# A change to a kernel

A Trainium2 kernel in raw Bass. Each change is traced through the code before it is run; then its result is given, and at the end why.

## The inputs

From the reference program:

~~~python
D_MODEL = 1024
BATCH = 1
SEQ = 256
DEPTH = 2
D_MIX = D_MODEL
GLA_HEADS = 4
GLA_DV = D_MIX // 2 // GLA_HEADS
GLA_DK = GLA_DV // 2
GLA_RANK = 16
GLA_GATE_NORM = 16.0
HG_HEADS = 4
HG_DK = 128
HG_DV = D_MIX // 2 // HG_HEADS
CHUNK = 64
D_FF_DENSE = 2816
N_EXPERTS = 8
TOP_K = 2
D_FF_EXPERT = 3584
PLE_DIM = 256
EPS = 1e-6
HEAD_EPS = 1e-5
F_MIN = 1e-6
GLA_QK = GLA_HEADS * GLA_DK
GLA_V = GLA_HEADS * GLA_DV
HG_K = HG_HEADS * HG_DK
HG_V = HG_HEADS * HG_DV
IN_SPLIT_SIZES = (GLA_QK, GLA_QK, GLA_V, GLA_V, GLA_RANK, GLA_RANK,
                  HG_K, HG_K, HG_K, HG_V, HG_V)
D_IN_PROJ = sum(IN_SPLIT_SIZES)
kernel_name = "hybrid_gla_hgrn2_moe_bidir_encoder"
_drawn_inputs = setup_inputs
def setup_inputs(seed: int = 0) -> dict:
    key = jax.random.key(seed)
    ks = jax.random.split(key, 24)
    f32 = jnp.float32
    def nrm(k, shape, fan_in):
        return jax.random.normal(k, shape, f32) * (fan_in ** -0.5)
    def gain(k, shape):
        return 1.0 + 0.05 * jax.random.normal(k, shape, f32)
    n_dense = (DEPTH + 1) // 2
    n_moe = DEPTH // 2
    return {
        "x": jax.random.normal(ks[0], (BATCH, SEQ, D_MODEL), f32),
        "p": jax.random.normal(ks[1], (DEPTH, BATCH, SEQ, PLE_DIM), f32),
        "w_in": nrm(ks[2], (DEPTH, D_MODEL, D_IN_PROJ), D_MODEL),
        "gla_wg2": nrm(ks[3], (DEPTH, 2, GLA_RANK, GLA_QK), GLA_RANK),
        "gla_bg": 0.1 * jax.random.normal(ks[4], (DEPTH, 2, GLA_QK), f32),
        "hg_lb_logits": jax.random.normal(ks[5], (DEPTH, 2, HG_K), f32),
        "gla_onorm": gain(ks[6], (DEPTH, GLA_DV)),
        "hg_onorm": gain(ks[7], (DEPTH, HG_DV)),
        "w_out": nrm(ks[8], (DEPTH, D_MIX, D_MODEL), D_MIX),
        "norm_mix": gain(ks[9], (DEPTH, D_MODEL)),
        "norm_ffn": gain(ks[10], (DEPTH, D_MODEL)),
        "w_dense_gate": nrm(ks[11], (n_dense, D_MODEL, D_FF_DENSE), D_MODEL),
        "w_dense_up": nrm(ks[12], (n_dense, D_MODEL, D_FF_DENSE), D_MODEL),
        "w_dense_down": nrm(ks[13], (n_dense, D_FF_DENSE, D_MODEL), D_FF_DENSE),
        "w_router": nrm(ks[14], (n_moe, D_MODEL, N_EXPERTS), D_MODEL),
        "w_exp_gate": nrm(ks[15], (n_moe, N_EXPERTS, D_MODEL, D_FF_EXPERT), D_MODEL),
        "w_exp_up": nrm(ks[16], (n_moe, N_EXPERTS, D_MODEL, D_FF_EXPERT), D_MODEL),
        "w_exp_down": nrm(ks[17], (n_moe, N_EXPERTS, D_FF_EXPERT, D_MODEL), D_FF_EXPERT),
        "w_ple_proj": nrm(ks[18], (DEPTH, PLE_DIM, D_MODEL), PLE_DIM),
        "w_ple_gate": nrm(ks[19], (DEPTH, D_MODEL, D_MODEL), D_MODEL),
        "norm_ple": gain(ks[20], (DEPTH, D_MODEL)),
        "norm_final": gain(ks[21], (D_MODEL,)),
    }
def setup_inputs(seed=0):
    import zlib
    import numpy as np
    out = dict(_drawn_inputs(seed))
    spreads = {}
    factors = {}
    for name, (base, spread) in spreads.items():
        noise = np.random.default_rng([zlib.crc32(name.encode()), seed]).standard_normal(out[name].shape)
        drawn = base * np.exp(spread * noise) if base else spread * noise
        out[name] = __import__('jax').numpy.asarray(drawn.astype(out[name].dtype))
    for name, factor in factors.items():
        out[name] = (out[name] * factor).astype(out[name].dtype)
    return out
~~~

## The kernel

This version passes the check below. Parts that the changes do not touch are left out, as marked.

~~~python
from contextlib import ExitStack
import concourse.bass as bass
import numpy as np
from concourse import mybir
F32 = mybir.dt.float32
BF16 = mybir.dt.bfloat16
F32R = mybir.dt.float32r
I32 = mybir.dt.int32
U32 = mybir.dt.uint32
ACT = mybir.ActivationFunctionType
ALU = mybir.AluOpType
P = 128
D = 1024
T = 256
NT = T // P
KD = D // P
DEPTH = 2
EPS, HEAD_EPS, F_MIN = 1e-6, 1e-5, 1e-6
LN_F_MIN = -13.815510557964274
CHUNK = 64
# ... lines 21 to 24 left out
FG = 256
RING = 6
SLOT = 2048
SPLIT_RING = 3
SUB = 8
SUB_SCALE = 2.0 ** -14
LEVELS = (8, 16, 32)
# ... lines 32 to 39 left out
O_MASK = 0
# ... lines 41 to 44 left out
O_RST = O_ONE + P
NCONST = O_RST + T
HEADS = [[(u, 64 * hh, 64, 2 * u + hh) for hh in range(2)] for u in range(2)] + \
        [[(u, 0, P, 4 + u - 2)] for u in range(2, 6)]
PAIRS = [[(hd, t) for hd in heads for t in range(NT)] for heads in HEADS]
GROUPS_OF = [2 * len(p) for p in PAIRS]
NGROUP = sum(GROUPS_OF)
GROUP0 = [sum(GROUPS_OF[:u]) for u in range(6)]
# ... lines 53 to 69 left out
    for L in range(DEPTH):
# ... lines 71 to 84 left out
    for n, (name, engine) in enumerate(order):
# ... lines 86 to 88 left out
def trunk_kernel(nc, x, p, w_in, gla_wg2, gla_bg, hg_lb_logits, gla_onorm, hg_onorm, w_out, norm_mix,
# ... lines 90 to 92 left out
    with ctx:
        def sb(name, shape, dt=F32):
            return ctx.enter_context(nc.sbuf_tensor(name, shape, dt))
        def sem(name):
            return ctx.enter_context(nc.semaphore(name))
        def shared(first, second):
            places = []
            for tiles in (first, second):
                with ExitStack() as scope:
                    places.append([scope.enter_context(nc.sbuf_tensor(name, shape, dt)) for name, shape, dt in tiles])
            size = max(sum(4 * int(np.prod(shape[1:])) for _, shape, _ in tiles) for tiles in (first, second))
            ctx.enter_context(nc.sbuf_tensor("place_of_" + first[0][0], [P, size // 4], F32))
            return places
# ... lines 106 to 116 stand in the diff
            [("SG", [P, 2, 512], F32), ("HS", [P, 2, 512], F32), ("HH", [P, 2, 512], F32R),
             ("HL", [P, 2, 512], F32R), ("VH", [P, KD, CAP], F32R), ("VL", [P, KD, CAP], F32R),
             ("YH", [P, D], F32R), ("YL", [P, D], F32R), ("PICK", [P, NT, CAP], F32), ("PICKT", [P, T], F32R)])
        NF = G[:, 0, 0:4, :].rearrange("p a b -> p (a b)")
        CST = sb("CST", [P, NCONST])
        RV = sb("RV", [NROW, P])
        RC = sb("RC", [P, NROW])
        LB = sb("LB", [P, 4, 8])
        LBX = sb("LBX", [P, 6, 8])
        TOT = sb("TOT", [P, 2, 6, 4])
        EF = sb("EF", [P, 2, 6, 4])
        WG2 = sb("WG2", [2 * RANK, DEPTH, 2, T])
        GLT = sb("GLT", [2 * RANK, T])
        PIN = sb("PIN", [P, DEPTH, NT, PLE])
        PH = sb("PH", [P, 2, T], F32R)
        PL = sb("PL", [P, 2, T], F32R)
# ... lines 133 to 136 left out
        HST = sb("HST", [P, 3, 16])
        ZB = sb("ZB", [1, 512], BF16)
        RT = sb("RT", [P, 24, 16])
# ... lines 140 to 145 left out
        psum = [ctx.enter_context(nc.psum_tensor(f"bank{i}", [P, 512], F32)) for i in range(8)]
# ... lines 147 to 152 left out
        reset = CST[:, O_RST:O_RST + T]
# ... lines 154 to 156 left out
        high_ready = sem("high_ready")
        split_ready = sem("split_ready")
# ... lines 159 to 162 left out
        slot_full = [sem(f"slot_full{i}") for i in range(RING)]
# ... lines 164 to 174 left out
        forget_ready = sem("forget_ready")
        logf_ready = sem("logf_ready")
        softplus_step = sem("softplus_step")
        sums_ready = sem("sums_ready")
        edge_ready = sem("edge_ready")
        diff_ready = sem("diff_ready")
        exp_ready = sem("exp_ready")
        diag_ready = sem("diag_ready")
        decayed_ready = sem("decayed_ready")
        score_full = sem("score_full")
        masked = sem("masked")
        summed = sem("summed")
        av_done = sem("av_done")
        osq = sem("head_squares")
# ... lines 189 to 224 left out
        assert ND % 2 == 1 and NG % 2 == 0 and (3 * NG) % RING == 0
        UNITS = []
        for L in range(DEPTH):
            UNITS += [("in", L, part, piece) for part, piece, form, _ in PROJ if form != "decay"]
# ... lines 229 to 233 left out
                UNITS += [("dd", ND - 1), ("pp", L)] + [("pg", L, n) for n in range(4)]
        U0 = {u: n for n, u in enumerate(UNITS)}
        UE = len(UNITS)
        TAIL = [("pp", 1)] + [("pg", 1, n) for n in range(4)]
        NSMALL = 9 + 3 * DEPTH
# ... lines 239 to 250 stand in the diff
            sp.dma_start(h[:, :, :], x[0].rearrange("(t p) d -> p t d", p=P)).then_inc(x_in, 16)
            small = [
                (CST[:, :], consts),
                (RV[C_MIX:C_MIX + 16, :], norm_mix.rearrange("l (k p) -> (l k) p", p=P)),
                (RV[C_FFN:C_FFN + 16, :], norm_ffn.rearrange("l (k p) -> (l k) p", p=P)),
# ... lines 256 to 270 left out
            def load(n, src, further=0):
                if not isinstance(further, int) or n + further >= RING:
                    sp.wait_ge(split_ready, further + n - RING + 1)
                dst = ring[:, n % RING, :].rearrange("p (k n) -> p k n", k=src.shape[1])
                sp.dma_start(dst, src).then_inc(slot_full[n % RING], 16)
# ... lines 276 to 325 left out
            sp.dma_start(out[0].rearrange("(t p) d -> p t d", p=P), hn[:, :, :]).then_inc(out_done, 16)
# ... lines 327 to 336 left out
        def data(eng, name):
            _, engine, n = number[name]
            eng.wait_ge(emptied[engine], n)
        @block.tensor
        def _(pe):
            mm = nc.tensor.matmul
            def split(n, further=0):
                pe.wait_ge(split_ready, n + 1 + further)
# ... lines 345 to 378 left out
            nc.tensor.transpose(psum[7][:, 0:NROW], RV[:, :], ident[0:NROW, 0:NROW]).then_inc(filled, 1)
# ... lines 380 to 400 left out
            def scan(L):
                data(pe, ("hfb", 1, L))
                data(pe, ("hv", 1, L))
                waiting = []
                def scores(g, ins):
                    n = L * NGROUP + g
# ... lines 407 to 409 left out
                    for keys, k_ap, q_ap in ins:
                        last = mm(psum[4 + n % 4][keys, c * P:(c + 1) * P], k_ap, q_ap, start=True, stop=True)
                        c += keys.stop == P
                    last.then_inc(score_full, 1)
                def weighted(g, sources, head, t, first, final):
                    n = L * NGROUP + g
                    if g % 2:
# ... lines 417 to 445 stand in the diff
                            if len(waiting) > 2:
                                weighted(*waiting.pop(0))
                for w in waiting:
                    weighted(*w)
            def mix_out(L):
                pe.wait_ge(y_ready, L + 1)
                turn_tokens(("yT", L), 4)
                for n in range(4):
                    tokens(psum[n], cols(split(U0[("out", L, n)])), (XH, XL)).then_inc(filled, 1)
            def dense():
                for n in range(4):
                    data(pe, ("mix", 0, n))
                for b in range(4):
                    mm(psum[b][:, :], ZB[0:1, 0:P], ZB[0:1, :], start=True, stop=False, skip_group_check=True)
                first = U0[("dg", 0)]
                def gate_up(half, n, further, free):
                    for c in range(2):
                        if free is not None:
                            pe.wait_ge((silu_ready, hs_ready)[c], free)
                        columns(psum[4 + c + 2 * half], cols(split(n + c, further))).then_inc(gu_full[c], 1)
# ... lines 466 to 486 left out
            def route():
# ... lines 488 to 503 left out
                mm(bank[:, 16:24], ones, m[:, 8:16], start=False, stop=True).then_inc(filled, 1)
# ... lines 505 to 512 left out
            def job(j):
# ... lines 514 to 519 left out
                def gate_or_up(f, half, which, n, on, wait):
# ... lines 521 to 527 left out
                def turn(f, half, wait):
# ... lines 529 to 544 left out
                def step(f, half, n, on, wait, turn_wait=True, first=False):
                    gate_or_up(f, half, 0, n, on, wait)
                    turn(f - 1, 1 - half, turn_wait)
                    gate_or_up(f, half, 1, n + 1, on, wait)
# ... lines 549 to 555 left out
                step(1, 1, UE + 2, further, False, turn_wait=False, first=True)
                step(2, 0, UE + 5, further, True, turn_wait=False)
# ... lines 558 to 568 left out
                for t in range(NT):
                    for c in range(2):
                        bank, place = psum[4 + 2 * t + c][:, :], PICKT[:, t * P:(t + 1) * P]
                        mm(bank, place, YH[:, c * 512:(c + 1) * 512], start=True, stop=False)
                        mm(bank, place, YL[:, c * 512:(c + 1) * 512], start=False, stop=True).then_inc(scat_full, 1)
            def ple(L, base, further):
# ... lines 575 to 579 left out
                for n in range(4):
                    tokens(psum[n], w, (PH, PL), 2, slice(n * FG, (n + 1) * FG)).then_inc(filled, 1)
                for n in range(4):
                    tokens(psum[4 + n], cols(split(base + 1 + n, further)), (XH, XL)).then_inc(filled, 1)
            for L in range(DEPTH):
# ... lines 585 to 589 left out
                if L == 0:
                    dense()
                    ple(0, U0[("pp", 0)], 0)
# ... lines 593 to 600 left out
        def both_ways(t, offset, m, step):
            return part_of(t, offset, [[step + m, 2], [2 * m, T // (2 * m)], [1, m]])
        @block.scalar
        def _(act):
            fn = nc.scalar.activation
            def take(name, bank):
                act.wait_ge(filled, number[name][0])
# ... lines 608 to 614 stand in the diff
            def scaled_high(name, first_bank, column):
                for b in range(4):
                    bank = take(name + (b,), first_bank + b)
                    for c in range(2):
                        col = column(2 * b + c)
                        last = fn(XH[:, 2 * b + c, :], bank[:, c * T:(c + 1) * T], ACT.Copy, scale=RC[:, col:col + 1])
                    last.then_inc(xh_ready, 1)
            for n in range(SPLIT_RING):
                high(n)
            act.wait_ge(lb_shifted, 1)
            fn(LBX[:, 3:5, :], LBX[:, 1:3, :], ACT.Exp).then_inc(lb_exp, 1)
            fn(WRH[:, :, :], WR[:, :, :], ACT.Copy).then_inc(router_high, 1)
            def norm(r):
                if r == 0:
                    act.wait_ge(x_in, 16)
                else:
                    act.wait_ge(h_ready, r)
                for t in range(NT):
                    fn(hn[:, t, :], h[:, t, :], ACT.Square, accum_out=STAT[:, 0, r, t:t + 1]).then_inc(squares, 1)
# ... lines 634 to 645 stand in the diff
                    if engine == "a":
                        bank = take((part, piece, L), PROJ_BANK[part, piece])
                        two = bank[:, :].rearrange("p (a n) -> p a n", a=2)
                        if form == "tok":
                            c = piece * FG + (512 if part == "hr" else 0)
                            fn(SR[:, :, c:c + FG], two, ACT.Silu).then_inc(emptied["a"], 1)
                        elif part == "hq":
                            fn(Q[:, 2 + 2 * piece:4 + 2 * piece, :], two, ACT.Silu).then_inc(emptied["a"], 1)
                        else:
                            d, u = (0 if part == "hff" else 1), 2 + 2 * piece
                            fn(G[:, d, u:u + 2, :], two, ACT.Sigmoid)
# ... lines 657 to 692 stand in the diff
                high(last_unit + 2)
                scaled_high(("yT", L), 4, lambda k: (C_GON if k < 4 else C_HON) + L)
                high(last_unit + 3)
                for n in range(4):
                    follow(("out", L, n))
            def dense():
                first = U0[("dg", 0)]
                def step(f, half, turns, wait):
                    n = first + 3 * (f if isinstance(f, int) else 2 - half) + 2
# ... lines 702 to 704 left out
                    fn(SG[:, half, :], psum[4 + 2 * half][:, :], ACT.Silu).then_inc(silu_ready, 1)
# ... lines 706 to 714 left out
                    fn(HH[:, half, :], HS[:, half, :], ACT.Copy).then_inc(hh_ready, 1)
# ... lines 716 to 726 left out
            def gather_high(j):
                for b in range(2):
                    act.wait_ge(gather_full, 2 * j + b + 1)
                    for k in range(4 * b, 4 * b + 4):
                        c = C_FFN + KD + k
                        last = fn(VH[:, k, :], psum[2 + b][:, (k % 4) * P:(k % 4 + 1) * P], ACT.Copy,
                                  scale=RC[:, c:c + 1])
                    last.then_inc(vh_ready, 1)
            def job(j):
                base, jt = NG * j, 3 * NG // RING * j
                def silu(f, half, wait):
# ... lines 738 to 740 left out
                    fn(SG[:, half, 0:FG], psum[4 + 2 * half][:, 0:FG], ACT.Silu).then_inc(e_silu, 1)
                def turned(f, half, wait):
# ... lines 743 to 745 left out
                    fn(HH[:, half, 0:FG], psum[2 + half][:, 0:FG], ACT.Copy).then_inc(e_hh, 1)
                def step(f, half, n, turns, wait, turned_wait):
                    silu(f, half, wait)
                    turned(f - 1, 1 - half, turned_wait)
# ... lines 750 to 755 left out
                fn(PICKT[:, :], psum[2][:, 0:T], ACT.Copy).then_inc(pickT_ready, 1)
# ... lines 757 to 774 left out
                for c in range(2):
                    fn(YH[:, c * 512:(c + 1) * 512], psum[c][:, :], ACT.Copy).then_inc(yh_ready, 1)
                gather_high(j + 1)
                high(UE + 3 * NG + 2, jt)
            def ple(L, base, turns):
                fn(PH[:, :, :], take(("pT", L), 7)[:, :].rearrange("p (a n) -> p a n", a=2),
                   ACT.Copy).then_inc(xh_ready, 1)
# ... lines 782 to 784 left out
                for n in range(4):
# ... lines 786 to 788 left out
                    fn(SG[:, n % 2, :], bank[:, :], ACT.Sigmoid).then_inc(emptied["a"], 1)
                    if L == 0 or n < 1:
                        high(base + SPLIT_RING + 1 + n, turns)
            for L in range(DEPTH):
# ... lines 793 to 800 left out
                else:
                    for t in range(NT):
                        act.wait_ge(rt_shift, t + 1)
                        fn(RT[:, 2, t * 8:(t + 1) * 8], RT[:, 1, t * 8:(t + 1) * 8], ACT.Exp,
                           accum_out=RT[:, 3, t:t + 1]).then_inc(rt_exp, 1)
# ... lines 806 to 810 left out
                    further = 3 * NG // RING * nj
                norm(3 * L + 2)
                ple(L, U0[("pp", 0)] if L == 0 else UE, further)
            norm(6)
        @block.gpsimd
# ... lines 816 to 841 stand in the diff
            tt, ts, stt = nc.vector.tensor_tensor, nc.vector.tensor_scalar, nc.vector.scalar_tensor_tensor
            steps = [0]
            def link(ins):
                steps[0] += 1
                ins.then_inc(dve_step, 1)
                dve.wait_ge(dve_step, steps[0])
            def take(name, bank):
                dve.wait_ge(filled, number[name][0])
                return psum[bank]
# ... lines 851 to 857 stand in the diff
            nc.vector.memset(JC[:, :, :], 0.0)
            link(nc.vector.memset(EF[:, :, :, :], 1.0))
            for n in range(SPLIT_RING):
                low(n)
            nc.vector.tensor_copy(RC[:, :], take("rows", 7)[:, 0:NROW]).then_inc(emptied["v"], 1)
            data(dve, "rows")
            l0, l1 = RC[:, C_LB:C_LB + 8], RC[:, C_LB + 8:C_LB + 16]
            link(tt(LBX[:, 0, :], l0, l1, ALU.max))
            tt(LBX[:, 1, :], l0, LBX[:, 0, :], ALU.subtract)
            tt(LBX[:, 2, :], l1, LBX[:, 0, :], ALU.subtract).then_inc(lb_shifted, 1)
            dve.wait_ge(lb_exp, 1)
            link(tt(LBX[:, 5, :], LBX[:, 3, :], LBX[:, 4, :], ALU.add))
            link(nc.vector.reciprocal(LBX[:, 0, :], LBX[:, 5, :]))
            tt(LBX[:, 1, :], LBX[:, 3, :], LBX[:, 0, :], ALU.mult)
            link(tt(LBX[:, 2, :], LBX[:, 4, :], LBX[:, 0, :], ALU.mult))
# ... lines 873 to 877 left out
            tt(WRL[:, :, :], WR[:, :, :], WRH[:, :, :].bitcast(F32), ALU.subtract).then_inc(router_ready, 1)
            def scaled_low(name, first_bank, column, high_count):
                for b in range(4):
                    dve.wait_ge(xh_ready, high_count + b + 1)
                    bank = take(name + (b,), first_bank + b)
                    for c in range(2):
                        col = column(2 * b + c)
                        last = stt(XL[:, 2 * b + c, :], bank[:, c * T:(c + 1) * T], RC[:, col:col + 1],
                                   XH[:, 2 * b + c, :].bitcast(F32), ALU.mult, ALU.subtract)
                    last.then_inc(emptied["v"], 1)
            def norm(r, col):
                dve.wait_ge(squares, 2 * r + 2)
                ts(STAT[:, 1, r, :], STAT[:, 0, r, :], 1.0 / D, EPS, ALU.mult, ALU.add).then_inc(mean_ready, 1)
                dve.wait_ge(root_ready, r + 1)
                link(nc.vector.reciprocal(STAT[:, 0, r, :], STAT[:, 2, r, :]))
                for t in range(NT):
                    last = ts(hn[:, t, :], h[:, t, :], STAT[:, 0, r, t:t + 1], None, ALU.mult)
                if col is None:
                    link(last)
                    dve.wait_ge(last_in, 16)
                    tt(hn[:, :, :], hn[:, :, :], NF[:, :].unsqueeze(1).to_broadcast([P, NT, D]),
                       ALU.mult).then_inc(h_ready, 1)
                    return
# ... lines 901 to 906 stand in the diff
                        two = bank[:, :].rearrange("p (a n) -> p a n", a=2)
                    if part == "glr":
                        nc.vector.tensor_copy(GLT[:, :], bank[0:2 * RANK, 0:T]).then_inc(emptied["v"], 1)
                    elif part == "gq":
                        ts(Q[:, 0:2, :], two, float(P // 2) ** -0.5, None, ALU.mult).then_inc(emptied["v"], 1)
                    elif part == "gk":
                        nc.vector.tensor_copy(K[:, 0, 0:2, :], two)
                        nc.vector.tensor_copy(K[:, 1, 0:2, :], two).then_inc(emptied["v"], 1)
                    elif part == "z":
                        for u in range(2):
                            c = C_BG + 4 * L + 2 * piece + u
                            last = ts(G[:, piece, u, :], bank[:, u * T:(u + 1) * T], RC[:, c:c + 1], None, ALU.add)
                        last.then_inc(emptied["v"], 1)
                    elif part in ("gv", "hv"):
                        c = (0 if part == "gv" else 512) + piece * FG
                        nc.vector.tensor_copy(V[:, :, c:c + FG], two).then_inc(emptied["v"], 1)
                    if form != "decay" and U0[("in", L, part, piece)] + SPLIT_RING <= last_unit:
                        low(U0[("in", L, part, piece)] + SPLIT_RING)
                    if part == "gq":
                        data(dve, ("hq", 1, L))
                        ts(Q[:, 2:6, :], Q[:, 2:6, :], float(P) ** -0.5, None, ALU.mult)
                        data(dve, ("hfb", 1, L))
                        for d in range(2):
                            for u in range(4):
                                c = 4 * d + u
                                ts(K[:, d, 2 + u, :], K[:, d, 2 + u, :], LB[:, 2 + L, c:c + 1], None, ALU.mult)
                                last = ts(G[:, d, 2 + u, :], G[:, d, 2 + u, :], LB[:, 2 + L, c:c + 1],
# ... lines 934 to 1008 stand in the diff
                link(nc.vector.reciprocal(HST[:, 0, :], HST[:, 2, :]))
                for g in range(2):
# ... lines 1011 to 1017 stand in the diff
                low(last_unit + 2)
                scaled_low(("yT", L), 4, lambda k: (C_GON if k < 4 else C_HON) + L, 17 * L + 4)
                low(last_unit + 3)
                for n in range(4):
                    two = take(("mix", L, n), n)[:, :].rearrange("p (a n) -> p a n", a=2)
                    hv = h[:, :, n * FG:(n + 1) * FG]
                    tt(hv, two, hv, ALU.add).then_inc(emptied["v"], 1)
                    low(U0[("out", L, n)] + SPLIT_RING)
                data(dve, ("mix", L, 3))
                nc.vector.memset(LBX[:, 0, 0:1], 0.0).then_inc(h_ready, 1)
            def dense():
                first = U0[("dg", 0)]
                def step(f, half, further):
                    static = isinstance(f, int)
                    n = first + 3 * (f if static else 2 - half) + 2
# ... lines 1033 to 1038 left out
                    tt(HS[:, half, :], psum[5 + 2 * half][:, :], SG[:, half, :], ALU.mult).then_inc(hs_ready, 1)
                    low(first + 4 if static and f == 0 else n + 1, further)
                    dve.wait_ge(hh_ready, f + 1)
                    tt(HL[:, half, :], HS[:, half, :], HH[:, half, :].bitcast(F32), ALU.subtract).then_inc(hidden_ready, 1)
# ... lines 1043 to 1052 left out
                for t in range(NT):
                    for c in range(2):
                        hv = h[:, t, c * 512:(c + 1) * 512]
                        last = tt(hv, psum[2 * t + c][:, :], hv, ALU.add)
                last.then_inc(h_ready, 1)
            def route():
# ... lines 1059 to 1061 left out
                for t in range(NT):
                    w = slice(8 * t, 8 * t + 8)
                    link(nc.vector.max(RT[:, 5, w], lg[:, w]))
                    ts(sh[:, w], lg[:, w], RT[:, 5, 8 * t:8 * t + 1], None, ALU.subtract).then_inc(rt_shift, 1)
# ... lines 1066 to 1082 left out
                tt(picks, RT[:, 9, :], RT[:, 10, :], ALU.add).then_inc(rt_mask, 1)
# ... lines 1084 to 1110 left out
            def picks(j):
# ... lines 1112 to 1114 left out
                for t in range(NT):
                    ts(PICK[:, t, :], iota, PLACE[:, t:t + 1], None, ALU.is_equal).then_inc(pick_ready, 1)
# ... lines 1117 to 1124 left out
            def job(j):
# ... lines 1126 to 1129 left out
                def hidden(f, half, wait):
# ... lines 1131 to 1134 left out
                    tt(HS[:, half, 0:FG], psum[5 + 2 * half][:, 0:FG], SG[:, half, 0:FG], ALU.mult).then_inc(e_hid, 1)
                def turned(f, half):
                    dve.wait_ge(e_hh, base + f + 1)
                    tt(HL[:, half, 0:FG], psum[2 + half][:, 0:FG], HH[:, half, 0:FG].bitcast(F32),
                       ALU.subtract).then_inc(e_ht, 1)
                def step(f, half, n, on, wait):
                    turned(f - 1, 1 - half)
                    low(UE + n, on)
                    hidden(f, half, wait)
# ... lines 1144 to 1167 left out
                for t in range(NT):
                    for c in range(2):
                        dve.wait_ge(scat_full, 4 * j + 2 * t + c + 1)
                        hv = h[:, t, c * 512:(c + 1) * 512]
                        stt(hv, psum[4 + 2 * t + c][:, :], GATE[:, t:t + 1], hv,
                            ALU.mult, ALU.add).then_inc(scat_done, 1)
                low(UE + 3 * NG + 2, further)
            def ple(L, base, further):
                dve.wait_ge(xh_ready, 17 * L + 13)
                two = take(("pT", L), 7)[:, :].rearrange("p (a n) -> p a n", a=2)
                tt(PL[:, :, :], two, PH[:, :, :].bitcast(F32), ALU.subtract).then_inc(emptied["v"], 1)
                scaled_low(("normT", 3 * L + 2), 3, lambda k: C_PLE + KD * L + k, 17 * L + 13)
                low(base + SPLIT_RING, further)
                for n in range(4):
                    bank = take(("pp", L, n), n)
                    data(dve, ("pg", L, n))
                    tt(HS[:, n % 2, :], bank[:, :], SG[:, n % 2, :], ALU.mult).then_inc(emptied["v"], 1)
                    data(dve, ("pp", L, n))
                    hv = h[:, :, n * FG:(n + 1) * FG]
# ... lines 1187 to 1228 left out
    for i, (shape, dtype) in enumerate(_OUTS):
# ... lines 1230 to 1235 left out
~~~

## The check

Each version is built for the chip and then run in the instruction-level simulator with its race detector on. The run must end, and the outputs must be finite and agree with the reference within bounds. A version can fail by a data race, a semaphore race, a deadlock, NaN or inf, wrong values, a read of memory that it has not written, or a refusal by the build. The simulator fills memory that was never written with NaN and refuses most reads of bytes that still belong to an earlier tile.

## Change 1, to the kernel above

~~~diff
--- before.py
+++ after.py
@@ -106,11 +106,10 @@
         ring = sb("ring", [P, RING, SLOT])
         h = sb("h", [P, NT, D])
         hn = sb("hn", [P, NT, D])
-        XH = sb("XH", [P, KD, T], F32R)
-        XL = sb("XL", [P, KD, T], F32R)
-        (B, X, A), (WH, WL) = shared(
-            [("B", [P, 2, 6, T], F32), ("X", [P, 2, 8, 2, T], F32), ("A", [P, 4, 512], F32)],
-            [("WH", [P, SPLIT_RING, SLOT], F32R), ("WL", [P, SPLIT_RING, SLOT], F32R)])
+        (XH, XL), (X2,) = shared([("XH", [P, KD, T], F32R), ("XL", [P, KD, T], F32R)],
+                                 [("X2", [P, 8, 2, T], F32)])
+        (W,), (X,) = shared([("W", [P, SPLIT_RING, 2, SLOT], F32R)], [("X", [P, SPLIT_RING, 8, 2, T], F32)])
+        assert 8 * 2 * T == 2 * SLOT
         (V, SR, Q, K, G), (SG, HS, HH, HL, VH, VL, YH, YL, PICK, PICKT) = shared(
             [("V", [P, NT, D], F32), ("SR", [P, NT, D], F32), ("Q", [P, 6, T], F32), ("K", [P, 2, 6, T], F32),
              ("G", [P, 2, 6, T], F32)],
@@ -239,12 +238,21 @@
         def col_view(w):
             return w.rearrange("(k p) n -> p k n", p=P)
         def cols(s):
-            return [w[:, s, :].rearrange("p (k n) -> p k n", k=KD) for w in (WH, WL)]
+            return [W[:, s, i, :].rearrange("p (k n) -> p k n", k=KD) for i in range(2)]
         def rows(s):
-            return [w[:, s, :].rearrange("p (k n) -> p k n", k=2) for w in (WH, WL)]
+            return [W[:, s, i, :].rearrange("p (k n) -> p k n", k=2) for i in range(2)]
+        def decayed(L, u):
+            last = U0[("in", L, "hv", 1)]
+            return X2[:, :, :, :] if u % 3 == 2 else X[:, (last - 2 + u % 3) % SPLIT_RING, :, :, :]
+        def masked_scores(L, n):
+            slot = U0[("in", L, "hv", 1)] % SPLIT_RING
+            return X[:, slot, 0:4, :, :].rearrange("p a d t -> p a (d t)")[:, n % 4, :]
+        def head_output(head, t):
+            c = 2 * t + head % 2
+            return psum[head // 2][:, c * P:(c + 1) * P]
         def part_of(t, offset, dims):
-            a = t[:, :, :, :] if len(t.shape) == 4 else (t[:, :, :] if len(t.shape) == 3 else t[:, :, :, :, :])
-            return bass.AP(a.tensor, offset, [a.ap[0]] + [[s, n] for s, n in dims])
+            a = t[(slice(None),) * len(t.shape)]
+            return bass.AP(a.tensor, a.offset + offset, [a.ap[0]] + [[s, n] for s, n in dims])
         block = ctx.enter_context(nc.Block())
         @block.sync
         def _(sp):
@@ -417,29 +425,31 @@
                         pe.wait_ge(masked, n + 1)
                     else:
                         pe.wait_ge(summed, n // 2 + 1)
-                    o = psum[t + 2 * (head // 4)][:, (head % 4) * P:(head % 4 + 1) * P]
+                    o = head_output(head, t)
                     for c, s in enumerate(sources):
-                        last = mm(o, A[:, n % 4, c * P:(c + 1) * P], V[:, s, head * P:(head + 1) * P],
+                        last = mm(o, masked_scores(L, n)[:, c * P:(c + 1) * P], V[:, s, head * P:(head + 1) * P],
                                   start=(first and c == 0), stop=(final and c == len(sources) - 1),
                                   skip_group_check=True)
                     last.then_inc(av_done, 1)
                 g = 0
                 for u in range(6):
-                    b, n = (L * 6 + u) % 2, L * 6 + u
+                    xb, n = decayed(L, u), L * 6 + u
                     pe.wait_ge(diag_ready, 2 * n + 2)
-                    pe.wait_ge(decayed_ready, 10 * n + 10)
+                    pe.wait_ge(decayed_ready, 10 * n + 4)
                     for (_, p0, kd, head), t in PAIRS[u]:
                         dims, at = slice(p0, p0 + kd), slice(t * P, (t + 1) * P)
                         cross = 1 - t
                         half = [slice(t * P, t * P + CHUNK), slice(t * P + CHUNK, (t + 1) * P)]
                         whole = slice(0, P)
-                        groups = [[(whole, X[dims, b, 1, d, at], X[dims, b, 0, d, at]) for d in range(2)] +
-                                  [(whole, X[dims, b, s, 0, at], X[dims, b, s, 1, at]) for s in (2, 3)],
-                                  [(whole, X[dims, b, 4, 0, at], X[dims, b, 4, 1, at])] +
-                                  [(slice(d * CHUNK, (d + 1) * CHUNK), X[dims, b, 6, d, half[d]], X[dims, b, 5, d, at])
+                        groups = [[(whole, xb[dims, 1, d, at], xb[dims, 0, d, at]) for d in range(2)] +
+                                  [(whole, xb[dims, s, 0, at], xb[dims, s, 1, at]) for s in (2, 3)],
+                                  [(whole, xb[dims, 4, 0, at], xb[dims, 4, 1, at])] +
+                                  [(slice(d * CHUNK, (d + 1) * CHUNK), xb[dims, 6, d, half[d]], xb[dims, 5, d, at])
                                    for d in range(2)] +
-                                  [(whole, X[dims, b, 7, cross, 0:P], X[dims, b, 7, cross, P:2 * P])]]
+                                  [(whole, xb[dims, 7, cross, 0:P], xb[dims, 7, cross, P:2 * P])]]
                         for i, ins in enumerate(groups):
+                            if i == 1:
+                                pe.wait_ge(decayed_ready, 10 * n + 10)
                             scores(g, ins)
                             waiting.append((g, [[t, t], [t, t, 1 - t]][i], head, t, i == 0, i == 1))
                             g += 1
@@ -608,7 +618,7 @@
                 return psum[bank]
             def high(n, turns=0):
                 act.wait_ge(slot_full[n % RING], 16 * (n // RING + 1) + 16 * turns)
-                fn(WH[:, n % SPLIT_RING, :], ring[:, n % RING, :], ACT.Copy).then_inc(high_ready, 1)
+                fn(W[:, n % SPLIT_RING, 0, :], ring[:, n % RING, :], ACT.Copy).then_inc(high_ready, 1)
             def follow(u):
                 used(act, u)
                 high(U0[u] + SPLIT_RING)
@@ -634,12 +644,13 @@
                 act.wait_ge(mean_ready, r + 1)
                 fn(STAT[:, 2, r, :], STAT[:, 1, r, :], ACT.Sqrt).then_inc(root_ready, 1)
                 data(act, "rows")
-            def head_squares(g):
-                for t in range(NT):
-                    for hd in range(4):
-                        n = 8 * g + 4 * t + hd
-                        fn(hn[:, t, 512 * g + hd * P:512 * g + (hd + 1) * P], psum[2 * g + t][:, hd * P:(hd + 1) * P],
-                           ACT.Square, accum_out=HST[:, 0, n:n + 1]).then_inc(osq, 1)
+            def head_squares(L, bank, unit):
+                act.wait_ge(av_done, L * NGROUP + GROUP0[unit] + GROUPS_OF[unit])
+                for head in (2 * bank, 2 * bank + 1):
+                    for t in range(NT):
+                        n = 8 * (head // 4) + 4 * t + head % 4
+                        fn(hn[:, t, head * P:(head + 1) * P], head_output(head, t), ACT.Square,
+                           accum_out=HST[:, 0, n:n + 1]).then_inc(osq, 1)
             def mixer(L):
                 last_unit = U0[("in", L, "hv", 1)]
                 for part, piece, form, engine in PROJ:
@@ -657,36 +668,37 @@
                             fn(K[:, d, u:u + 2, :], two, ACT.Sigmoid, scale=-1.0).then_inc(emptied["a"], 1)
                     if form != "decay" and U0[("in", L, part, piece)] + SPLIT_RING <= last_unit:
                         follow(("in", L, part, piece))
-                act.wait_ge(forget_ready, L + 1)
-                fn(G[:, :, 2:6, :], G[:, :, 2:6, :], ACT.Ln).then_inc(logf_ready, 1)
-                data(act, ("z", 1, L))
-                soft = hn[:, 0, :].rearrange("p (d u t) -> p d u t", d=2, u=2)
-                fn(soft, G[:, :, 0:2, :], ACT.Abs).then_inc(softplus_step, 1)
-                act.wait_ge(softplus_step, 3 * L + 1)
-                fn(soft, soft, ACT.Exp, scale=-1.0).then_inc(softplus_step, 1)
-                act.wait_ge(softplus_step, 3 * L + 2)
-                fn(soft, soft, ACT.Ln, bias=1.0).then_inc(softplus_step, 1)
+                    if part == "gk":
+                        act.wait_ge(forget_ready, L + 1)
+                        fn(G[:, :, 2:6, :], G[:, :, 2:6, :], ACT.Ln).then_inc(logf_ready, 1)
+                    if (part, piece) == ("z", 1):
+                        data(act, ("z", 1, L))
+                        soft = hn[:, 0, :].rearrange("p (d u t) -> p d u t", d=2, u=2)
+                        fn(soft, G[:, :, 0:2, :], ACT.Abs).then_inc(softplus_step, 1)
+                        act.wait_ge(softplus_step, 3 * L + 1)
+                        fn(soft, soft, ACT.Exp, scale=-1.0).then_inc(softplus_step, 1)
+                        act.wait_ge(softplus_step, 3 * L + 2)
+                        fn(soft, soft, ACT.Ln, bias=1.0).then_inc(softplus_step, 1)
                 act.wait_ge(sums_ready, L + 1)
                 for d, place, c in ((0, 0, 1), (0, 3, 2), (1, 1, 2), (1, 2, 1)):
                     fn(EF[:, d, :, place], TOT[:, d, :, c], ACT.Exp).then_inc(edge_ready, 1)
                 for u in range(6):
-                    n, b = L * 6 + u, (L * 6 + u) % 2
+                    n, xb = L * 6 + u, decayed(L, u)
                     act.wait_ge(diff_ready, 5 * n + 1)
-                    fn(X[:, b, 1, :, :], X[:, b, 0, :, :], ACT.Exp, scale=-1.0).then_inc(exp_ready, 1)
-                    fn(X[:, b, 0, :, :], X[:, b, 0, :, :], ACT.Exp).then_inc(exp_ready, 1)
+                    fn(xb[:, 1, :, :], xb[:, 0, :, :], ACT.Exp, scale=-1.0).then_inc(exp_ready, 1)
+                    fn(xb[:, 0, :, :], xb[:, 0, :, :], ACT.Exp).then_inc(exp_ready, 1)
                     for i, m in enumerate(LEVELS):
                         act.wait_ge(diff_ready, 5 * n + 2 + i)
                         for role in range(2):
-                            v = X[:, b, 2 + i, role, :]
+                            v = xb[:, 2 + i, role, :]
                             fn(v, v, ACT.Exp, scale=1.0 if role else -1.0).then_inc(exp_ready, 1)
-                    fn(X[:, b, 5, :, :], B[:, :, u, :], ACT.Exp).then_inc(exp_ready, 1)
+                    fn(xb[:, 5, :, :], G[:, :, u, :], ACT.Exp).then_inc(exp_ready, 1)
                     act.wait_ge(diff_ready, 5 * n + 5)
-                    fn(X[:, b, 6, :, :], X[:, b, 6, :, :], ACT.Exp).then_inc(exp_ready, 1)
-                    if u == 3:
-                        act.wait_ge(av_done, L * NGROUP + GROUP0[2])
-                        head_squares(0)
-                act.wait_ge(av_done, (L + 1) * NGROUP)
-                head_squares(1)
+                    fn(xb[:, 6, :, :], xb[:, 6, :, :], ACT.Exp).then_inc(exp_ready, 1)
+                    if u > 3:
+                        head_squares(L, u - 4, u - 4)
+                head_squares(L, 2, 3)
+                head_squares(L, 3, 5)
                 act.wait_ge(omean, L + 1)
                 fn(HST[:, 2, :], HST[:, 1, :], ACT.Sqrt).then_inc(oroot, 1)
                 high(last_unit + 1)
@@ -816,26 +828,26 @@
         def _(pool):
             for L in range(DEPTH):
                 for u in range(6):
-                    n, b = L * 6 + u, (L * 6 + u) % 2
+                    n, xb = L * 6 + u, decayed(L, u)
                     def times(dst, src, other, ready):
                         pool.wait_ge(exp_ready, 10 * n + ready)
                         nc.gpsimd.tensor_tensor(dst, src, other, ALU.mult).then_inc(decayed_ready, 1)
                     for i, m in enumerate(LEVELS):
-                        v = both_ways(X, (b * 8 + 2 + i) * 2 * T, m, 0)
+                        v = both_ways(xb, (2 + i) * 2 * T, m, 0)
                         times(v, v, both_ways(K, u * T, m, 6 * T), 3 + 2 * i)
-                        v = X[:, b, 2 + i, 1, :]
+                        v = xb[:, 2 + i, 1, :]
                         times(v, v, Q[:, u, :], 4 + 2 * i)
-                    times(X[:, b, 5, :, :], X[:, b, 5, :, :], part_of(Q, u * T, [[0, 2], [1, T]]), 9)
-                    times(X[:, b, 6, :, :], X[:, b, 6, :, :], K[:, :, u, :], 10)
+                    times(xb[:, 5, :, :], xb[:, 5, :, :], part_of(Q, u * T, [[0, 2], [1, T]]), 9)
+                    times(xb[:, 6, :, :], xb[:, 6, :, :], K[:, :, u, :], 10)
                     pool.wait_ge(edge_ready, 4 * L + 4)
                     pool.wait_ge(decayed_ready, 10 * n + 8)
-                    o5, o6, o7 = ((b * 8 + a) * 2 * T for a in (5, 6, 7))
+                    o5, o6, o7 = (a * 2 * T for a in (5, 6, 7))
                     ef = u * 4
-                    times(part_of(X, o7, [[T, 2], [CHUNK, 2], [1, CHUNK]]),
-                          part_of(X, o6, [[T + P, 2], [CHUNK, 2], [1, CHUNK]]),
+                    times(part_of(xb, o7, [[T, 2], [CHUNK, 2], [1, CHUNK]]),
+                          part_of(xb, o6, [[T + P, 2], [CHUNK, 2], [1, CHUNK]]),
                           part_of(EF, ef, [[24, 2], [1, 2], [0, CHUNK]]), 10)
-                    times(part_of(X, o7 + P, [[T, 2], [CHUNK, 2], [1, CHUNK]]),
-                          part_of(X, o5 + P, [[T - P, 2], [CHUNK, 2], [1, CHUNK]]),
+                    times(part_of(xb, o7 + P, [[T, 2], [CHUNK, 2], [1, CHUNK]]),
+                          part_of(xb, o5 + P, [[T - P, 2], [CHUNK, 2], [1, CHUNK]]),
                           part_of(EF, ef + 2, [[24, 2], [1, 2], [0, CHUNK]]), 10)
         @block.vector
         def _(dve):
@@ -851,7 +863,7 @@
             def low(n, further=0):
                 dve.wait_ge(high_ready, n + 1 + further)
                 s = n % SPLIT_RING
-                tt(WL[:, s, :], ring[:, n % RING, :], WH[:, s, :].bitcast(F32), ALU.subtract).then_inc(split_ready, 1)
+                tt(W[:, s, 1, :], ring[:, n % RING, :], W[:, s, 0, :].bitcast(F32), ALU.subtract).then_inc(split_ready, 1)
             nc.vector.memset(WG2[:, :, :, :], 0.0).then_inc(zeroed, 1)
             nc.vector.memset(ZB[:, :], 0.0)
             nc.vector.memset(JF[:, :], 0.0)
@@ -901,6 +913,44 @@
                 last.then_inc(hn_ready, 1)
             def mixer(L):
                 last_unit = U0[("in", L, "hv", 1)]
+                g2 = G[:, :, 0:2, :].rearrange("p d u t -> p d (u t)")
+                soft = hn[:, 0, :].rearrange("p (d n) -> p d n", d=2)
+                def chunk_sums(units):
+                    for u in units:
+                        nc.vector.tensor_tensor_scan(G[:, 0, u, :], reset, G[:, 0, u, :], 0.0, ALU.mult, ALU.add)
+                        back = part_of(G, (6 + u) * T + T - 1, [[-1, T]])
+                        last = nc.vector.tensor_tensor_scan(back, reset, back, 0.0, ALU.mult, ALU.add)
+                    return last
+                def difference(u, part):
+                    n, xb = L * 6 + u, decayed(L, u)
+                    if part == 0:
+                        if u >= 3:
+                            dve.wait_ge(score_full, L * NGROUP + GROUP0[u - 2])
+                        tt(part_of(xb, 0, [[T, 2], [SUB, T // SUB], [1, SUB]]),
+                           part_of(G, u * T, [[6 * T, 2], [SUB, T // SUB], [1, SUB]]),
+                           part_of(G, u * T + SUB // 2 - 1, [[6 * T, 2], [SUB, T // SUB], [0, SUB]]),
+                           ALU.subtract).then_inc(diff_ready, 1)
+                    if part < 3:
+                        m = LEVELS[part]
+                        for role, first, step in ((0, 0, 6 * T), (1, 6 * T, -6 * T)):
+                            last = tt(both_ways(xb, (2 + part) * 2 * T + role * T, m, 0),
+                                      both_ways(G, first + u * T, m, step),
+                                      part_of(G, first + u * T + m - 1 + role,
+                                              [[step + (1, -1)[role], 2], [2 * m, T // (2 * m)], [0, m]]),
+                                      ALU.subtract)
+                        last.then_inc(diff_ready, 1)
+                    else:
+                        tt(part_of(xb, 6 * 2 * T, [[T, 2], [CHUNK, 4], [1, CHUNK]]),
+                           part_of(TOT, u * 4, [[24, 2], [1, 4], [0, CHUNK]]),
+                           part_of(G, u * T, [[6 * T, 2], [CHUNK, 4], [1, CHUNK]]),
+                           ALU.subtract).then_inc(diff_ready, 1)
+                def diagonal(u):
+                    n, xb = L * 6 + u, decayed(L, u)
+                    dve.wait_ge(exp_ready, 10 * n + 2)
+                    stt(xb[:, 0, :, :], xb[:, 0, :, :], SUB_SCALE, part_of(Q, u * T, [[0, 2], [1, T]]),
+                        ALU.mult, ALU.mult).then_inc(diag_ready, 1)
+                    stt(xb[:, 1, :, :], xb[:, 1, :, :], SUB_SCALE, K[:, :, u, :],
+                        ALU.mult, ALU.mult).then_inc(diag_ready, 1)
                 for part, piece, form, engine in PROJ:
                     if engine == "v":
                         bank = take((part, piece, L), PROJ_BANK[part, piece])
@@ -934,75 +984,46 @@
                                           LB[:, L, c:c + 1], ALU.mult, ALU.add)
                         link(last)
                         ts(G[:, :, 2:6, :], G[:, :, 2:6, :], F_MIN, None, ALU.max).then_inc(forget_ready, 1)
-                dve.wait_ge(softplus_step, 3 * L + 3)
-                data(dve, ("z", 1, L))
-                g2 = G[:, :, 0:2, :].rearrange("p d u t -> p d (u t)")
-                soft = hn[:, 0, :].rearrange("p (d n) -> p d n", d=2)
-                link(stt(g2, g2, 0.0, soft, ALU.min, ALU.subtract))
-                link(ts(g2, g2, 1.0 / 16.0, LN_F_MIN, ALU.mult, ALU.max))
-                dve.wait_ge(logf_ready, L + 1)
-                for d in range(2):
-                    for u in range(6):
-                        last = nc.vector.tensor_tensor_scan(B[:, d, u, :], reset, G[:, d, u, :], 0.0,
-                                                            ALU.mult, ALU.add)
-                link(last)
-                link(nc.vector.tensor_copy(TOT[:, :, :, :], B[:, :, :, CHUNK - 1:T:CHUNK]))
-                back = B[:, 1, :, :]
-                link(tt(back, G[:, 1, :, :], back, ALU.subtract))
-                chunks = part_of(B, 6 * T, [[T, 6], [CHUNK, 4], [1, CHUNK]])
-                tt(chunks, chunks, part_of(TOT, 24, [[4, 6], [1, 4], [0, CHUNK]]), ALU.add).then_inc(sums_ready, 1)
-                dve.wait_ge(sums_ready, L + 1)
-                def differences(u):
-                    n, b = L * 6 + u, (L * 6 + u) % 2
-                    if n >= 2:
-                        dve.wait_ge(score_full, ((n - 1) // 6) * NGROUP + GROUP0[(n - 1) % 6])
-                    x0 = b * 8 * 2 * T
-                    tt(part_of(X, x0, [[T, 2], [SUB, T // SUB], [1, SUB]]),
-                       part_of(B, u * T, [[6 * T, 2], [SUB, T // SUB], [1, SUB]]),
-                       part_of(B, u * T + SUB // 2 - 1, [[6 * T, 2], [SUB, T // SUB], [0, SUB]]),
-                       ALU.subtract).then_inc(diff_ready, 1)
-                    for i, m in enumerate(LEVELS):
-                        for role, first, step in ((0, 0, 6 * T), (1, 6 * T, -6 * T)):
-                            last = tt(both_ways(X, x0 + (2 + i) * 2 * T + role * T, m, 0),
-                                      both_ways(B, first + u * T, m, step),
-                                      part_of(B, first + u * T + m - 1 + role,
-                                              [[step + (1, -1)[role], 2], [2 * m, T // (2 * m)], [0, m]]),
-                                      ALU.subtract)
-                        last.then_inc(diff_ready, 1)
-                    tt(part_of(X, x0 + 6 * 2 * T, [[T, 2], [CHUNK, 4], [1, CHUNK]]),
-                       part_of(TOT, u * 4, [[24, 2], [1, 4], [0, CHUNK]]),
-                       part_of(B, u * T, [[6 * T, 2], [CHUNK, 4], [1, CHUNK]]),
-                       ALU.subtract).then_inc(diff_ready, 1)
-                def diagonal(u):
-                    n, b = L * 6 + u, (L * 6 + u) % 2
-                    dve.wait_ge(exp_ready, 10 * n + 2)
-                    stt(X[:, b, 0, :, :], X[:, b, 0, :, :], SUB_SCALE, part_of(Q, u * T, [[0, 2], [1, T]]),
-                        ALU.mult, ALU.mult).then_inc(diag_ready, 1)
-                    stt(X[:, b, 1, :, :], X[:, b, 1, :, :], SUB_SCALE, K[:, :, u, :],
-                        ALU.mult, ALU.mult).then_inc(diag_ready, 1)
+                    if (part, piece) == ("z", 1):
+                        dve.wait_ge(logf_ready, L + 1)
+                        chunk_sums(range(2, 6))
+                        dve.wait_ge(softplus_step, 3 * L + 3)
+                        data(dve, ("z", 1, L))
+                        link(stt(g2, g2, 0.0, soft, ALU.min, ALU.subtract))
+                        link(ts(g2, g2, 1.0 / 16.0, LN_F_MIN, ALU.mult, ALU.max))
+                        link(chunk_sums(range(2)))
+                        nc.vector.tensor_copy(TOT[:, 0, :, :], G[:, 0, :, CHUNK - 1:T:CHUNK])
+                        nc.vector.tensor_copy(TOT[:, 1, :, :], G[:, 1, :, 0:T:CHUNK]).then_inc(sums_ready, 1)
+                        dve.wait_ge(sums_ready, L + 1)
+                    if (part, piece) == ("gv", 1):
+                        for i in range(4):
+                            difference(0, i)
+                    elif (part, piece) == ("hv", 0):
+                        diagonal(0)
+                        for i in range(4):
+                            difference(1, i)
                 def mask(g):
                     n = L * NGROUP + g
                     w = 384 if g % 2 else 512
                     dve.wait_ge(score_full, n + 1)
                     if n >= 4:
                         dve.wait_ge(av_done, n - 3)
-                    tt(A[:, n % 4, 0:w], psum[4 + n % 4][:, 0:w], CST[:, O_MASK + (g % 2) * 512:][:, 0:w],
+                    tt(masked_scores(L, n)[:, 0:w], psum[4 + n % 4][:, 0:w], CST[:, O_MASK + (g % 2) * 512:][:, 0:w],
                        ALU.mult).then_inc(masked, 1)
                 def add_up(g):
                     n = L * NGROUP + g
                     dve.wait_ge(masked, n + 1)
-                    tt(A[:, n % 4, 0:256], A[:, n % 4, 0:256], A[:, n % 4, 256:512], ALU.add).then_inc(summed, 1)
-                differences(0)
-                diagonal(0)
+                    a = masked_scores(L, n)
+                    tt(a[:, 0:256], a[:, 0:256], a[:, 256:512], ALU.add).then_inc(summed, 1)
                 for u in range(6):
-                    if u < 5:
-                        differences(u + 1)
                     for g in range(GROUPS_OF[u]):
                         mask(GROUP0[u] + g)
                         if g % 2:
                             add_up(GROUP0[u] + g - 1)
                         if g == 1 and u < 5:
                             diagonal(u + 1)
+                        if g < 4 and u < 4:
+                            difference(u + 2, g)
                 dve.wait_ge(osq, 16 * L + 16)
                 ts(HST[:, 1, :], HST[:, 0, :], 1.0 / P, HEAD_EPS, ALU.mult, ALU.add).then_inc(omean, 1)
                 dve.wait_ge(oroot, L + 1)
@@ -1011,7 +1032,7 @@
                     for t in range(NT):
                         for hd in range(4):
                             n, c = 8 * g + 4 * t + hd, 512 * g + hd * P
-                            last = stt(hn[:, t, c:c + P], psum[2 * g + t][:, hd * P:(hd + 1) * P],
+                            last = stt(hn[:, t, c:c + P], head_output(4 * g + hd, t),
                                        HST[:, 0, n:n + 1], SR[:, t, c:c + P], ALU.mult, ALU.mult)
                 last.then_inc(y_ready, 1)
                 low(last_unit + 1)
~~~

### Trace

1. The diff, hunk by hunk.
 - Buffers: XH/XL share a place with X2. W `[P, 3, 2, 2048]` shares one with X `[P, 3, 8, 2, 256]`. B, A, WH and WL go.
 - Helpers: `cols`, `rows`, `decayed`, `masked_scores`, `head_output`, `part_of`.
 - PE scan: new output places in banks 0-3, operands through `xb`, `decayed_ready` waited at 4 and then 10.
 - Act: `high` writes W, `head_squares` goes per bank, Ln and softplus move into the projection loop.
 - Pool: the same ten products on `xb`.
 - DVE: `low` writes W, scans run in place in G, `differences` is split in four parts, the first units start during projection, `y` reads `head_output`.

2. Places. XH and XL are 8192 bytes each, 16384 together; X2 is 8·2·256·4 = 16384. W is 3·2·2048·4 = 49152 and X is 3·8·2·256·4 = 49152. The old layout held 16384 plus 53248, so space shrinks. One W slot is 4096 words, as is one X slot, so slot s covers the same bytes in both. `part_of` now adds `a.offset`: 0 for whole tiles, slot·4096 for `xb`. The pool offsets drop the old `b * 8` term accordingly.

3. In-place scans. Does the backward sum equal the old one? The old code formed G − prefix + total, the inclusive suffix sum per chunk. `part_of(G, (6 + u) * T + T - 1, [[-1, T]])` visits t = 255..0; `reset` is indexed by i = 255 − t, and chunk ends t = 255, 191, 127, 63 fall at i = 0, 64, 128, 192, so the carry clears there if `reset` is zero at chunk starts, as the old forward scan used it. The chunk total is then at t = 0, 64, ..., which `G[:, 1, :, 0:T:CHUNK]` takes. Each scan reads and writes the same element order, and the scans touch disjoint rows.

4. Ordering around G. Units 2-5 are scanned after `dve.wait_ge(logf_ready, L + 1)`, while Act may still run Abs on `G[:, :, 0:2, :]`, a disjoint range. Units 0-1 are rewritten only after `softplus_step` 3L+3, and each dependent step is linked. `link(chunk_sums(range(2)))` waits on the last scan before TOT reads; the Vector queue is FIFO per the Trainium skill's PSUM page, so the earlier scans are covered. The second TOT copy increments `sums_ready`, which DVE itself waits for. Act's new read `G[:, :, u, :]` comes after its own `sums_ready` wait.

5. Do the moved waits lock? Act at gk does `follow` first, then waits `forget_ready`. That comes from DVE at gq, which already waited for hq and hfb. At z Act waits for DVE's z drain, and DVE then waits for Act's softplus. With gq before gk and gk before z, each is reached. PROJ itself is left out, so the order cannot be checked directly. The moved code is consistent with that order and with gv 1, hv 0, hv 1 being the final three units, which `last - 2 + u % 3` also encodes.

6. Early writes over W. At gv 1, DVE has taken the filled bank, so PE has finished slot (last−2)%3; `difference(0, i)` then writes that slot. No `follow` refills it, since unit last−2+3 exceeds `last_unit`. At hv 0 the same holds for slot last−1. Is `diagonal(0)` at hv 0 stuck before hv 1? It needs exp_ready 10n+2; Act needs diff_ready 5n+1, already issued. PE's hv 1 needs low(last), issued at unit last−3. It closes.

7. X2 over XH/XL. `difference(2, 0)` follows `mask(0)`, which waited score_full; PE waited for hv 1's drain before scores, so projection reads of XH/XL are over. After the scan, Act rewrites XH only after every av_done and the yT fill, and DVE rewrites XL after `xh_ready`.

8. Reuse of the three buffers. GROUPS_OF is 8, 8, 4, 4, 4, 4; GROUP0 is 0, 8, 16, 20, 24, 28; NGROUP is 32. `difference(3, 0)` waits score_full 8 (unit 0 done), `difference(4, 0)` 16 (unit 1 done), and `difference(5, 0)` 20 (unit 2 done). `mask` at the same u has already waited 9, 17 and 21, so none blocks. PE's earlier wait on decayed_ready 10n+10 puts the old unit's pool work behind those scores. Act's slot-5 write follows diff_ready 5n+4, so it inherits the order.

9. Counters. Part 0 gives two diff_ready increments, parts 1-3 one each: five, in the order Act expects. Act gives ten exp_ready. Pool gives six level products, slots 5 and 6, and two for slot 7: ten. Can 10n+4 be too early? Group 0 reads slots 0, 1 (diag_ready 2n+2) and slots 2, 3, which are products 1-4. Group 1 reads 4-7 after 10n+10. Pool products stay in native partitions; the explicit wait for 10n+8 precedes the slot-7 reads of 5 and 6.

10. Scores. `masked_scores` is four rows of 512 words in slot last%3, free once hv 1 is taken. Row n%4 is reused after av_done n−3, meaning group n−4 was consumed. PE's own wait before reusing a score bank is left out; `scores` is unchanged there. Trip u=0: mask(0); mask(1), add_up(0), diagonal(1), whose exponentials need only differences issued at hv 0; mask(4) needs av_done 1, and PE runs weighted(0) after scores(2). At u=3 diagonal(4) needs exp_ready 10n+2 for unit 4, whose part 0 went out at u=2. At u=4 diagonal(5) needs Act past `head_squares(L, 0, 0)`, waiting 8 av_done, long met.

11. PSUM. Are accumulations in a bank broken by `start`, which clears the whole bank's bits? `waiting` is FIFO, so a head/t pair's two weighted groups are consecutive among writes to banks 0-3; no second group opens meanwhile, and only bits are cleared. Does Act read a bank PE still writes? Bank 0 holds heads 0, 1 (unit 0), bank 1 heads 2, 3 (unit 1), bank 2 heads 4, 5 (units 2, 3), bank 3 heads 6, 7 (units 4, 5). The waits are av_done 8, 16, 24 and 32: each bank is finished. Four calls of four squares give 16 for `osq`. HST columns and hn ranges equal the old ones, and `y` reads through the same `head_output`.

12. After the scan. `high(last_unit + 1)` writes W only after av_done 32 and `omean`, so PE, Pool and DVE have finished with X. hn as `soft` is read by DVE before the squares overwrite it, through sums_ready and diff_ready. SG and its neighbours over V..G are written in later stages only.

13. Weighing: no fault follows from the printed lines. The riskiest new access is the early write of `difference(0, i)` into the W slot; `take` of gv 1 closes it, given the unseen PROJ order. The forecast is a pass, with that order as the remaining doubt.

Verdict before the run: it passes the check (chance of passing: 85 in 100).

### Result

The version passed the check.

## Why change 1 passed

A near version failed with a data race:

~~~text
PsumBankConflict: PSUM bank conflict (core 0): Activation READ(bank0) and the earlier PE WRITE(bank0) both use PSUM bank 0, partitions 0-31, and nothing orders them: the earlier instruction is PE instruction #886 and engine Activation is only synchronized with PE instructions through #883.
Prior Instruction I-1415 :  PE Matmult out=[dt.float32@bank0_set+256:[[512, 128], [1, 128]]] in=[dt.float32@V_set+1280:[[2048, 128], [1, 128]], dt.float32@X_set+4864:[[12288, 128], [1, 128]]] start_tensor_calc=False stop_tensor_calc=True tile_size=(128, 128) tile_position=(0, 0)  update:S[av_done]++1
[cut]
~~~

From that version to this one (the hunks that bear on the fault; one other is left out):

~~~diff
--- before.py
+++ after.py
@@ -248,4 +248,7 @@
             slot = U0[("in", L, "hv", 1)] % SPLIT_RING
             return X[:, slot, 0:4, :, :].rearrange("p a d t -> p a (d t)")[:, n % 4, :]
+        def head_output(head, t):
+            c = 2 * t + head % 2
+            return psum[head // 2][:, c * P:(c + 1) * P]
         def part_of(t, offset, dims):
             a = t[(slice(None),) * len(t.shape)]
@@ -423,5 +426,5 @@
                     else:
                         pe.wait_ge(summed, n // 2 + 1)
-                    o = psum[t + 2 * (head // 4)][:, (head % 4) * P:(head % 4 + 1) * P]
+                    o = head_output(head, t)
                     for c, s in enumerate(sources):
                         last = mm(o, masked_scores(L, n)[:, c * P:(c + 1) * P], V[:, s, head * P:(head + 1) * P],
@@ -642,11 +645,11 @@
                 fn(STAT[:, 2, r, :], STAT[:, 1, r, :], ACT.Sqrt).then_inc(root_ready, 1)
                 data(act, "rows")
-            def head_squares(L, u):
-                act.wait_ge(av_done, L * NGROUP + GROUP0[u] + GROUPS_OF[u])
-                for (_, _, _, head), t in PAIRS[u]:
-                    n = 8 * (head // 4) + 4 * t + head % 4
-                    fn(hn[:, t, head * P:(head + 1) * P],
-                       psum[2 * (head // 4) + t][:, (head % 4) * P:(head % 4 + 1) * P],
-                       ACT.Square, accum_out=HST[:, 0, n:n + 1]).then_inc(osq, 1)
+            def head_squares(L, bank, unit):
+                act.wait_ge(av_done, L * NGROUP + GROUP0[unit] + GROUPS_OF[unit])
+                for head in (2 * bank, 2 * bank + 1):
+                    for t in range(NT):
+                        n = 8 * (head // 4) + 4 * t + head % 4
+                        fn(hn[:, t, head * P:(head + 1) * P], head_output(head, t), ACT.Square,
+                           accum_out=HST[:, 0, n:n + 1]).then_inc(osq, 1)
             def mixer(L):
                 last_unit = U0[("in", L, "hv", 1)]
@@ -693,8 +696,8 @@
                     act.wait_ge(diff_ready, 5 * n + 5)
                     fn(xb[:, 6, :, :], xb[:, 6, :, :], ACT.Exp).then_inc(exp_ready, 1)
-                    if u > 2:
-                        head_squares(L, u - 3)
-                for u in range(3, 6):
-                    head_squares(L, u)
+                    if u > 3:
+                        head_squares(L, u - 4, u - 4)
+                head_squares(L, 2, 3)
+                head_squares(L, 3, 5)
                 act.wait_ge(omean, L + 1)
                 fn(HST[:, 2, :], HST[:, 1, :], ACT.Sqrt).then_inc(oroot, 1)
~~~

The easiest break is Act squaring a finished head while PE still accumulates another head in the same PSUM bank. The rule comes from the message and the Trainium skill's PSUM page: two engines on one bank and quadrant must be ordered, even at disjoint columns.

The near version placed a head at `psum[t + 2 * (head // 4)]`, so bank 0 held heads 0 to 3 of t = 0. Its `head_squares(L, u)` waited only for its own unit. For unit 0 that is `av_done` 8 in a layer, while unit 1 still writes heads 2 and 3.

The message fits. Output `bank0_set+256` is column 256, and `V_set+1280` is source 1, head 2. The instruction is thus the last matmul of head 2, t = 0, group 9 of its layer. The reader is likely unit 0's square; the message names only an Activation read of bank 0.

`return psum[head // 2][:, c * P:(c + 1) * P]` gives each bank one head pair. The calls `head_squares(L, u - 4, u - 4)`, `head_squares(L, 2, 3)` and `head_squares(L, 3, 5)` wait for 8, 16, 24 and 32 groups within a layer, after which that bank has no scan write left. The kernel before the change waited for `GROUP0[2]`, 16, before reading banks 0 and 1.

On a chip. No chip run of this version is shown, and a pass in the simulator leaves that open.

The trace in hindsight. The forecast was right. Step 11 decided it: banks 0 to 3 hold head pairs, and the waits 8, 16, 24 and 32 recount correctly from `GROUP0` and `GROUPS_OF`. Step 13 ranked the early `difference(0, i)` write as the riskiest access, while the near run's failure lay in the PSUM reads that step 11 had closed.

Steps 5 and 6 rested on the left-out order of PROJ, step 3 on the contents of `reset`, step 10 on PE's left-out wait before a score bank. The pass settles these for the simulated run: no deadlock, race or wrong sum arose there.

To carry over. When a reader is moved ahead while a scan still runs, list every head whose output shares the PSUM bank being read, and check that the wait covers the last write to that bank, not only to the columns read.
